# A change to a kernel

A Trainium2 kernel in raw Bass. Each change is traced through the code before it is run; then its result is given, and at the end why.

## The inputs

From the reference program:

~~~python
D_MODEL = 1024
BATCH = 1
SEQ = 256
DEPTH = 2
CHUNK = 64
EPS = 1e-6
POOL_WINDOWS = (2, 4, 8, 16)
POOL_GROUP = D_MODEL // 4
POOL_WIDTH = 4 * POOL_GROUP
SGU_LEN = 128
SGU_HEAD_DIM = 128
SGU_WIDTH = D_MODEL
SGU_HEADS = SGU_WIDTH // SGU_HEAD_DIM
GLA_HEADS = 4
GLA_KW = D_MODEL // 2
GLA_VW = D_MODEL
GLA_DK = GLA_KW // GLA_HEADS
GLA_DV = GLA_VW // GLA_HEADS
GLA_RANK = 16
GLA_TAU = 16.0
SB_HEAD_DIM = 128
SB_WIDTH = D_MODEL
SB_HEADS = SB_WIDTH // SB_HEAD_DIM
SB_QBLOCK = 128
EVEN_SIZES = (POOL_WIDTH, SGU_WIDTH, SGU_WIDTH, POOL_WIDTH + SGU_WIDTH)
ODD_SIZES = (GLA_KW, GLA_KW, GLA_VW, GLA_RANK, SB_WIDTH, SB_WIDTH, SB_WIDTH, GLA_VW + SB_WIDTH)
EVEN_IN = sum(EVEN_SIZES)
ODD_IN = sum(ODD_SIZES)
EVEN_MIX = POOL_WIDTH + SGU_WIDTH
ODD_MIX = GLA_VW + SB_WIDTH
N_EVEN = (DEPTH + 1) // 2
N_ODD = DEPTH // 2
DEPTH_2 = 1
MIX_WIDTH = D_MODEL
D_CONV = MIX_WIDTH // 2
D_SSM = MIX_WIDTH - D_CONV
CONV_HEAD_DIM = 64
CONV_HEADS = D_CONV // CONV_HEAD_DIM
def setup_inputs(seed=0):
    out = dict(first_inputs(seed))
    for name, value in second_inputs(seed + 1).items():
        if name != "x":
            out[name + "_2"] = value
    return out
def setup_inputs(seed=0):
    import zlib
    import numpy as np
    out = dict(_drawn_inputs(seed))
    spreads = {}
    factors = {'pool_scale': 4.191,
     'sgu_norm_g': 8.0,
     'sgu_b': 3.499,
     'gla_gate_b': 8.0,
     'gla_norm_g': 8.0,
     'ffn1_norm_2': 7.069,
     'lambda_re_2': 64.0,
     'lambda_im_2': 22.832,
     'log_dt_2': 26.8,
     'ssm_b_re_2': 32.608,
     'ssm_b_im_2': 33.008,
     'ssm_c_re_2': 34.808,
     'ssm_c_im_2': 32.248,
     'glu_b_2': 28.426,
     'out_norm_conv_2': 27.477,
     'out_norm_ssm_2': 24.925,
     'ffn2_norm_2': 8.0}
    for name, (base, spread) in spreads.items():
        noise = np.random.default_rng([zlib.crc32(name.encode()), seed]).standard_normal(out[name].shape)
        drawn = base * np.exp(spread * noise) if base else spread * noise
        out[name] = __import__('jax').numpy.asarray(drawn.astype(out[name].dtype))
    for name, factor in factors.items():
        out[name] = (out[name] * factor).astype(out[name].dtype)
    return out
~~~

## The kernel

This version passes the check below. Parts that the changes do not touch are left out, as marked.

~~~python
from contextlib import ExitStack
import numpy as np
import concourse.bass as bass
from concourse import mybir
F32 = mybir.dt.float32
F32R = mybir.dt.float32r
U32 = mybir.dt.uint32
I32 = mybir.dt.int32
ALU = mybir.AluOpType
ACT = mybir.ActivationFunctionType
MUL, ADD, SUB, MAX, MIN = ALU.mult, ALU.add, ALU.subtract, ALU.max, ALU.min
P = 128
T = 256
# ... lines 14 to 53 left out
    def wait_ge(self, sem, value):
        if value > self.seen.get(sem.name, 0):
            self.seen[sem.name] = value
            self.e.wait_ge(sem, value)
# ... lines 58 to 191 left out
def build(nc, I, out):
    ctx = ExitStack()
    with ctx:
        def sb(name, shape, dt=F32):
            return ctx.enter_context(nc.sbuf_tensor(name, shape, dt))
        def sem(name):
            return ctx.enter_context(nc.semaphore(name))
# ... lines 199 to 209 left out
        SQT = sb("SQT", [P, 8, T])
        RS = sb("RS", [P, 64])
# ... lines 212 to 219 left out
        pw = [ctx.enter_context(nc.psum_tensor(f"pw{i}", [P, 512], F32)) for i in range(4)]
        def ar(off, n):
            return AR[:, off:off + n]
        def v3(ap, a):
            return ap.rearrange("p (a n) -> p a n", a=a)
# ... lines 225 to 227 left out
        ones = cst[:, C_ONE:C_ONE + P]
# ... lines 229 to 255 left out
        def pack_loads(dma_start, a, s):
            r = 0
            for name, src, n in packs[a]:
                flat = src
                while len(flat.shape) > 1:
                    names = " ".join("abcd"[:len(flat.shape)])
# ... lines 262 to 272 left out
            return (s_adp, n) if m in ADA_PE else (s_ada, m + 1 - n)
        def slot(g):
            return ring[:, g % RING, :]
        s_ring = [sem(f"s_ring{i}") for i in range(RING)]
        def landed(g):
            return s_ring[g % RING], 16 * (g // RING + 1)
        def half_of(n):
            return 2 * main[n // 2] + n % 2
        d_id, d_cst, d_x = sem("d_id"), sem("d_cst"), sem("d_x")
        d_vec = [sem(f"d_vec{a}") for a in range(4)]
        n_vec = [16 * len(pk) for pk in packs[:3]] + [16 * (len(packs[3]) + 1)]
        d_sguw, d_sgub, d_glr, d_glw = sem("d_sguw"), sem("d_sgub"), sem("d_glr"), sem("d_glw")
        d_ssm = [sem(f"d_ssm{i}") for i in range(4)]
        s_dr = sem("s_dr")
        s_hi = sem("s_hi")
        s_lo = sem("s_lo")
        s_use = sem("s_use")
        s_ada = sem("s_ada")
        s_adp = sem("s_adp")
        s_mod = sem("s_mod")
        s_chk = sem("s_chk")
        s_gra = sem("s_gra")
        s_glt = sem("s_glt")
        s_silu = sem("s_silu")
        s_xr = sem("s_xr")
        s_gs = sem("s_gs")
        s_x2 = sem("s_x2")
        s_fill = sem("s_fill")
        s_bank = [sem(f"s_bank{i}") for i in range(4)]
        s_sil = sem("s_sil")
        s_lam = sem("s_lam")
        s_rr = sem("s_rr")
# ... lines 305 to 311 stand in the diff
        s_hl = sem("s_hl")
        s_x = sem("s_x")
        s_yh, s_yl = sem("s_yh"), sem("s_yl")
        s_acc = sem("s_acc")
        s_swt = sem("s_swt")
        s_pad = sem("s_pad")
        s_vsq = sem("s_vsq")
        s_vh = sem("s_vh")
        s_win = sem("s_win")
        s_zu = sem("s_zu")
        s_py = sem("s_py")
        s_sl = sem("s_sl")
        s_yf = sem("s_yf")
        s_pe = sem("s_pe")
        s_v, s_s, s_g = sem("s_v"), sem("s_s"), sem("s_g")
        s_dab, s_dmin, s_dln, s_dla = sem("s_dab"), sem("s_dmin"), sem("s_dln"), sem("s_dla")
        s_msk, s_bc, s_dd = sem("s_msk"), sem("s_bc"), sem("s_dd")
        s_ebl, s_e1, s_e2, s_e3 = sem("s_ebl"), sem("s_e1"), sem("s_e2"), sem("s_e3")
        s_kqe = sem("s_kqe")
        s_atm = sem("s_atm")
        s_st = sem("s_st")
        s_kea, s_ked = sem("s_kea"), sem("s_ked")
        s_sc = sem("s_sc")
        s_sp = sem("s_sp")
        s_spm = sem("s_spm")
        s_wm = sem("s_wm")
        s_sbo = sem("s_sbo")
        s_fg = sem("s_fg")
        s_co, s_sn, s_sm, s_cl = sem("s_co"), sem("s_sn"), sem("s_sm"), sem("s_cl")
        s_cm, s_cu, s_bk = sem("s_cm"), sem("s_cu"), sem("s_bk")
        s_tp, s_tz, s_tw = sem("s_tp"), sem("s_tz"), sem("s_tw")
# ... lines 343 to 394 left out
        CR = [v3(ar(14848 + 256 * i, 256), 4) for i in range(2)]
        BU = [v3(ar(15360 + 256 * i, 256), 16) for i in range(2)]
        CU = [v3(ar(15872 + 256 * i, 256), 16) for i in range(2)]
        XP = [ar(17408 + 1280 * i, 1280) for i in range(2)]
        DREP = ar(20128, 16)
        LC = v3(ar(20160, 16 * 12), 12)
        PW = [v3(ar(19968 + 80 * i, 80), 5) for i in range(2)]
        TX, TK = v3(ar(4096, 1024), 16), v3(ar(2048, 1024), 16)
        PS = [[ar(512 * i, 512) for i in range(4)], [ar(5120 + 512 * i, 512) for i in range(4)]]
        SH = [[v3(ar(7168 + 1024 * h + 512 * i, 512), 8) for i in range(2)] for h in range(2)]
        SY = [PS[h][2] for h in range(2)]
        UR, ZP = v3(ar(16384, 1024), 16), v3(ar(17408, 1032), 4)
        BG = [v3(ACC[:, 512 * i:512 * i + 512], 2) for i in range(2)]
        YCV, YS = v3(ar(18440, 1024), 4), v3(ar(19464, 1024), 4)
        OUT, FX = v3(ar(4096, 2048), 2), v3(ar(6144, 2048), 8)
        LA_, TH, _, SN, CN, LT1, LT2, LT3, CFR, CFI, LX1, LX2 = (LC[:, i, :] for i in range(12))
        XNW = ar(512 * 3, T)
        def fbuf(blk, m):
            return ar(512 * (blk % 4) + T * m, T)
        Y_EVEN, Y_ODD, Y_F1, Y_MIX, Y_F2 = 4, 12, 20, 31, 37
        Y_G0, Y_G1, Y_C0, Y_C1, Y_S0, Y_S1 = range(31, 37)
        y_user = {}
        for j in range(8):
            y_user[Y_EVEN + j], y_user[Y_ODD + j] = used(f"eo{j}"), used(f"oo{j}")
        for j in range(11):
            y_user[Y_F1 + j], y_user[Y_F2 + j] = used(f"f1d{j}"), used(f"f2d{j}")
        y_user[Y_C0], y_user[Y_C1], y_user[Y_S0], y_user[Y_S1] = (used(f"wo{j}") for j in range(4))
        y_user[Y_G0], y_user[Y_G1] = used("glu", 0), used("glu", 1)
        def y_free(i):
            return y_user[i - 3] if i >= 3 else (s_use, 0)
        L_EVEN, L_ODD, L_F1, L_MIX, L_F2 = range(5)
# ... lines 426 to 432 stand in the diff
            return (s_acc, 3 * L + q + 1) if q < 3 else used(TAIL[L])
        def urs(copy, j, quadrants):
            pb = v3(pw[place[f"wu{j}"]][:, :], 2).rearrange("p m (c s) -> p m c s", s=4)
            to = UR[:, 8 * j:8 * j + 8, :].rearrange("p (m q) c -> p m q c", q=4)
            for q in quadrants:
                for b in range(4):
                    last = copy(to[32 * b:32 * b + 32, :, q, :], pb[32 * q:32 * q + 32, :, :, 3 - b])
            return last
        full, gone, place = {}, {"ada0": (s_mod, 1), "ada1": (s_mod, 3)}, {}
        block = ctx.enter_context(nc.Block())
        @block.tensor
        def _(eng):
            p = Eng(eng, s_pe)
            side = Side()
            bank_n, fill_n, order = [0] * 4, [0], [0, 1, 2, 3]
            bank_free = [()] * 4
            cur = [0]
            def open_(name, until=None, hold=False):
                b = order.pop(0)
                if not hold:
                    order.append(b)
                for mark in bank_free[b]:
                    p.wait_ge(*mark)
                if until is None:
                    bank_n[b] += 1
                    until = (s_bank[b], bank_n[b])
                bank_free[b] = until if isinstance(until, list) else [until]
                gone[name] = bank_free[b][0]
                place[name] = b
                return pw[b]
            def back(name):
# ... lines 464 to 469 left out
            def mm(o, a, b, start=True, stop=True):
                return eng.matmul(o, a, b, start=start, stop=stop, skip_group_check=True)
            def mm3(o, a, b, start, stop):
                mm(o, a[0], b[0], start, False)
                mm(o, a[0], b[1], False, False)
                return mm(o, a[1], b[0], False, stop)
            def warm(n, name):
                pb = open_(name, (s_fill, fill_n[0] + 1))
                for _ in range(n):
                    last = mm(pb[:, 0:P], ident, ones)
                close(last, name)
            def ada(key):
                for what, c in plan.get(key, ()):
                    if what == "sum":
                        pb = open_(f"ada{c}", (s_chk, c - 1), True)
                        p.wait_ge(*ada_done(8 * c + 7))
                        for j in range(4):
                            last = mm(v3(pb[32 * j:32 * j + 32, 0:T], 8), ones[:, 0:32],
# ... lines 488 to 501 left out
            def hpair(L, k, sl=slice(0, T)):
                p.wait_ge(s_hl, 8 * L + k + 1)
                return hh[:, k, sl], hl[:, k, sl]
            def mm3s(L, k, outs, stationary, start, stop):
                p.wait_ge(s_hh, 8 * L + k + 1)
                for i, (o, a) in enumerate(zip(outs, stationary)):
                    mm(o, a[0], hh[:, k, :], start[i], False)
                    mm(o, a[1], hh[:, k, :], False, False)
                p.wait_ge(s_hl, 8 * L + k + 1)
                for o, a in zip(outs, stationary):
                    last = mm(o, a[0], hl[:, k, :], False, stop)
                return last
            def cols_T(L, name, until=None):
                k, a = unit(name)
                pb = open_(name, until)
                for half in range(2):
                    H, Lo = piece(2 * k + half, a)
                    for kk in range(4):
                        last = mm3s(L, 4 * half + kk, [pb[:, 0:T], pb[:, T:2 * T]],
                                    [(H[:, kk, m * P:m * P + P], Lo[:, kk, m * P:m * P + P]) for m in range(2)],
                                    (half == 0 and kk == 0, False), half == 1 and kk == 3)
                    last.then_inc(s_use, 1)
                full[name] = used(name)
            def cols_N(L, name):
                k, a = unit(name)
                pb = open_(name)
                for half in range(2):
                    H, Lo = piece(2 * k + half, a)
                    for kk in range(4):
                        hk = 4 * half + kk
                        p.wait_ge(s_hh, 8 * L + hk + 1)
                        for m in range(2):
                            mm(pb[:, m * T:m * T + T], hh[:, hk, m * P:m * P + P], H[:, kk, :],
                               half == 0 and kk == 0 and m == 0, False)
                            mm(pb[:, m * T:m * T + T], hh[:, hk, m * P:m * P + P], Lo[:, kk, :], False, False)
                        p.wait_ge(s_hl, 8 * L + hk + 1)
                        for m in range(2):
                            last = mm(pb[:, m * T:m * T + T], hl[:, hk, m * P:m * P + P], H[:, kk, :], False,
                                      half == 1 and kk == 3)
                    last.then_inc(s_use, 1)
                full[name] = used(name)
# ... lines 543 to 551 stand in the diff
                pb = open_(name, until, hold)
                p.wait_ge(s_r, z)
                for m in range(2):
                    last = mm(pb[:, m * P:m * P + P], RS[:, c + m:c + m + 1].to_broadcast([P, P]), ident)
                close(last, name)
            def out_rows(L, name, i, first, last_, tail=None, mid=None):
                k, a = unit(name)
                if first and L > 0:
                    p.wait_ge(s_x, X_FIN[L - 1] + 8)
                p.wait_ge(s_yl, i + 1)
                def product(W, h, n):
                    sl = slice(n * P, n * P + P)
                    return mm3(pacc[:, n, :], (W[0][:, 0, sl], W[1][:, 0, sl]), (YH[:, i % 3, h, :], YL[:, i % 3, h, :]),
                               first and h == 0 and n % 2 == 0, last_ and h == 1)
                if tail is not None:
                    W = [piece(2 * k + h, a) for h in range(2)]
                    for q in range(4):
                        for h in range(2):
                            for n in (2 * q, 2 * q + 1):
                                last = product(W[h], h, n)
                            if h == 1 and q < 3:
                                last.then_inc(s_acc, 1)
                            elif q == 3:
                                last.then_inc(s_use, 1)
                            tail(q, h)
                    return
                for h in range(2):
                    W = piece(2 * k + h, a)
                    for n in range(8):
                        last = product(W, h, n)
                    last.then_inc(s_use, 1)
                    if mid is not None and h == 0:
                        mid()
            def finish(L, weights=None):
# ... lines 586 to 592 stand in the diff
                        st["pb"] = open_(f"fin{L}", None, True)
                    if weights is not None and q >= 2 and h == 0:
# ... lines 595 to 602 stand in the diff
                return tail
            def norm_mod(L, z):
                ada("tail " + TAIL[L - 1])
                back(f"fin{L - 1}")
                if L >= L_MIX:
                    warm(5, f"warm{L}a")
                spread(f"r{L}", 0, z, (s_u, 8 * L + 8), True)
                warm(4, f"warm{L}b")
                back(f"r{L}")
            n0, n1, n2, n3 = pack_n
            def ada_half(m):
                c, g = m // 8, 2 * ada_units[m // 2] + m % 2
                p.wait_ge(s_silu, 1)
                p.wait_ge(*landed(g))
                for j in range(8):
                    last = mm(pacc[:, j, c * P:c * P + P], slot(g)[:, j * P:j * P + P],
                              SIL[:, m % 8:m % 8 + 1].to_broadcast([P, P]), m == 1 and j % 2 == 0, False)
                last.then_inc(s_adp, 1)
            def ada_sum(c, js, name):
                for j in js:
                    last = mm(pacc[:, j, c * P:c * P + P], (ACC, ACC2)[c][:, j * P:j * P + P], ones, False, True)
                close(last, name)
            p.wait_ge(d_id, 16)
            p.wait_ge(d_vec[0], n_vec[0])
            pb = open_("vc0")
            close(eng.transpose(pb[:, 0:n0], VR[0:n0, 0, :], ident[0:n0, 0:n0]), "vc0")
            ada_half(1)
            ada_half(3)
            def turn(x, name):
                for q in range(4):
                    pb = open_(f"{name}{q}")
# ... lines 634 to 664 left out
            for j in range(4):
                cols_N(L_EVEN, f"v{j}")
# ... lines 667 to 672 left out
            for j in range(4):
                cols_T(L_EVEN, f"a{j}")
            for j in range(4):
                cols_T(L_EVEN, f"u{j}")
            p.wait_ge(s_vh, 2)
            p.wait_ge(s_swt, 1)
            for q in range(4):
                pb = open_(f"z{q}")
                for m in range(2):
                    h = 2 * q + m
                    for n in range(2):
                        last = mm(pb[:, m * T + n * P:m * T + n * P + P], VV[:, n, h * P:h * P + P], swT[:, h, :])
                close(last, f"z{q}")
            for j in EORD:
# ... lines 687 to 704 left out
                cols_T(L_EVEN, f"eg{j}")
            for j in range(8):
                out_rows(L_EVEN, f"eo{j}", Y_EVEN + j, j == 0, j == 7, finish(L_EVEN) if j == 7 else None)
            norm_mod(L_ODD, 2)
            cols_T(L_ODD, "qk0")
            pb = open_("gl")
            p.wait_ge(s_grl, 1)
            for k in range(8):
                last = mm3(pb[0:16, 0:T], (GRH[:, k, :], GRL[:, k, :]), hpair(L_ODD, k), k == 0, k == 7)
            close(last, "gl")
            cols_T(L_ODD, "qk1")
# ... lines 716 to 719 left out
            for m in range(2):
                for q in range(2):
                    last = mm(lws[q][:, m * T:m * T + T], GLW[q][:, m * P:m * P + P], GLT[q])
                    if m == 1:
                        close(last, f"lw{q}")
            for j in range(2, 4):
                cols_T(L_ODD, f"qk{j}")
            for j in range(4):
                cols_N(L_ODD, f"gv{j}")
            p.wait_ge(s_kqe, 3)
            for blk in range(2):
                pb = open_(f"at{blk}")
                for h in range(4):
                    t0 = h * T + blk * P
                    mm(pb[:, h * P:h * P + P], T2[:, t0:t0 + P], GQ[:, t0:t0 + P])
                for h in range(4):
                    t0 = h * T + blk * P
                    last = mm(pb[0:64, h * P + 64:h * P + P], T3[:, t0:t0 + 64], GQ[:, t0 + 64:t0 + P])
                close(last, f"at{blk}")
            gates = iter(range(8))
            cols_T(L_ODD, f"og{next(gates)}")
# ... lines 741 to 746 left out
            cols_T(L_ODD, f"og{next(gates)}")
            p.wait_ge(*gone["kt"])
            p.wait_ge(*gone["gv3"])
            for q in range(2):
                pb = open_(f"st{q}", (s_st, 2 * q + 2))
                for m in range(2):
                    h = 2 * q + m
                    last = mm(pb[:, m * T:m * T + T], KT[:, h, :], GV[:, 0, h * T:h * T + T])
                close(last, f"st{q}")
            cols_T(L_ODD, f"og{next(gates)}")
# ... lines 757 to 760 left out
            for h in range(4):
                pb = open_(f"yc{h}")
                for v in range(2):
                    vs = slice(h * T + v * P, h * T + v * P + P)
                    for blk in range(2):
                        mm(pb[:, v * T + blk * P:v * T + blk * P + P], GV[:, blk, vs], AT[:, blk, h, :],
                           v == 0 and blk == 0, blk == 0)
                    last = mm(pb[:, v * T + P:v * T + T], ST[:, h, v * P:v * P + P], QS[:, h, :], False, True)
                close(last, f"yc{h}")
            cols_T(L_ODD, f"og{next(gates)}")
            cols_T(L_ODD, f"og{next(gates)}")
            pb = open_("gs")
            p.wait_ge(s_sq, 16)
            for e in range(2):
                for j in range(4):
                    mm(pb[32 * j:32 * j + 32, 0:T], ones[:, 0:32], SQT[:, 2 * j + e, :], e == 0, e == 1).then_inc(s_sqr, 1)
            sqr_n[0] += 8
            full["gs"] = (s_sqr, sqr_n[0])
            cols_T(L_ODD, f"og{next(gates)}")
            grs = [open_(f"gr{m}", None, True) for m in range(2)]
            p.wait_ge(s_r, 3)
            for q in range(2):
                if q == 1:
                    p.wait_ge(s_gra, 2)
                for m in range(2):
                    r = slice(64 * q + 32 * m, 64 * q + 32 * m + 1)
                    close(mm(grs[m][:, q * T:q * T + T], ones[r, :], SQT[r, 0, :]), f"gr{q}{m}")
# ... lines 788 to 790 left out
                cols_T(L_ODD, f"og{next(gates)}")
            for j in range(4):
                cols_N(L_ODD, f"sv{j}")
            def scores(h):
                pb = open_(f"sc{h}", None, True)
                mm(pb[:, 0:256], SK_[:, h, 0:128], SQ_[:, h, :])
                close(mm(pb[:, 256:384], SK_[:, h, 128:256], SQ_[:, h, 128:256], False, True), f"sc{h}")
            def weights(h):
                pb, sp = pw[place[f"sc{h}"]], SBP[h % 2]
                p.wait_ge(s_spm, 2 * h + 2)
                mm(pb[:, 0:256], negU, sp[:, 0:256], False, False)
                mm(pb[:, 128:256], negones, sp[:, 256:384], False, False)
                close(mm(pb[:, 256:384], negU, sp[:, 256:384], False, True), f"sw_{h}")
                back(f"sc{h}")
            def outs(h, pb):
                o, w = pb[:, (h % 2) * T:(h % 2) * T + T], SBE[h % 2]
                p.wait_ge(s_wm, 2 * h + 2)
                mm(o, SV_[:, 0, h * P:h * P + P], w[:, 0:256], h % 2 == 0, False)
                mm(o[:, 128:256], SV_[:, 1, h * P:h * P + P], w[:, 256:384], False, True).then_inc(s_sbo, 1)
            cols_T(L_ODD, "sq0")
            cols_T(L_ODD, "sk0")
            p.wait_ge(*gone["sv3"])
            for q in range(4):
# ... lines 814 to 817 left out
                if q < 3:
                    cols_T(L_ODD, f"sq{q + 1}")
                else:
                    out_rows(L_ODD, "oo0", Y_ODD, True, False)
                weights(2 * q)
                weights(2 * q + 1)
                if q < 3:
                    cols_T(L_ODD, f"sk{q + 1}")
                else:
                    out_rows(L_ODD, "oo1", Y_ODD + 1, False, False)
# ... lines 828 to 832 left out
            for j in range(2, 8):
                out_rows(L_ODD, f"oo{j}", Y_ODD + j, False, j == 7, finish(L_ODD, FG2) if j == 7 else None)
            def s5_weights():
# ... lines 836 to 856 left out
                for q in range(4):
                    for i in range(2):
                        for m in range(4):
                            last = mm(pb[32 * m:32 * m + 32, q * P:q * P + P], BK[i][:, 4 * q + m, :],
# ... lines 861 to 890 left out
            back("fin1")
# ... lines 892 to 899 left out
            ffn(L_F1, "f1", Y_F1)
            side.flush()
            norm_mod(L_MIX, 5)
            def s5_in(h):
# ... lines 904 to 910 left out
                for i in range(2):
                    for n in range(8):
                        last = mm(bks[i][:, 64 * n:64 * n + 64], BIN[h][i][:, n, :], UR[:, 8 * h + n, :], n == 0, True)
                    close(last, f"si{h}{i}")
            def s5_out(h):
# ... lines 916 to 918 left out
                for q in range(4):
                    for a in range(2):
                        n = 8 * h + 4 * a + q
                        mm(pb[64 * a:64 * a + 64, P * q:P * q + P], UR[:, n, :], TOEP[:, n, :], q == 0, False)
                p.wait_ge(s_shz, 1)
                for i in range(2):
                    p.wait_ge(s_sta, 2 * h + i + 1)
                    for q in range(4):
                        for a in range(2):
                            last = mm(pb[64 * a:64 * a + 64, P * q:P * q + P], SH[h][i][:, 4 * a + q, :],
                                      CL[i][:, 8 * h + 4 * a + q, 32:160], False, i == 1)
                close(last, f"sy{h}")
            def s5_turn(h):
                bks = [open_(f"yt{h}{a}") for a in range(2)]
                p.wait_ge(*gone[f"sy{h}"])
                for a in range(2):
                    r = slice(64 * a, 64 * a + 64)
                    for j in range(4):
                        last = eng.transpose(bks[a][:, 64 * j:64 * j + 64], SY[h][r, P * j:P * j + P], ident[r, r])
                    close(last, f"yt{h}{a}")
            side.rate = 0
            for j in range(2):
                cols_T(L_MIX, f"wu{j}", [(s_ura, j + 1), (s_urd, j + 1)])
            s5_in(0)
            cols_T(L_MIX, "wc0")
            s5_in(1)
            cols_T(L_MIX, "wv0")
            s5_out(0)
            cols_T(L_MIX, "wb0")
            s5_turn(0)
            cols_T(L_MIX, "wc1")
            s5_out(1)
            cols_T(L_MIX, "wv1")
            s5_turn(1)
            cols_T(L_MIX, "wb1")
            k, a = unit("glu")
            bks = [open_(f"gu{i}") for i in range(2)]
            for half in range(2):
                H, Lo = piece(2 * k + half, a)
                i = Y_G0 + half
                p.wait_ge(s_yl, i + 1)
                for n in range(4):
                    for kk in range(2):
                        sl = slice(n * P, n * P + P)
                        last = mm3(bks[n // 2][:, (n % 2) * T:(n % 2) * T + T], (H[:, kk, sl], Lo[:, kk, sl]),
                                   (YH[:, i % 3, kk, :], YL[:, i % 3, kk, :]), half == 0 and kk == 0 and n % 2 == 0,
                                   half == 1 and kk == 1)
                    if half == 1 and n == 2:
                        spread("cr", 0, 6)
                last.then_inc(s_use, 1)
# ... lines 969 to 981 stand in the diff
            out_rows(L_MIX, "wo1", Y_C1, False, False)
            out_rows(L_MIX, "wo2", Y_S0, False, False)
            out_rows(L_MIX, "wo3", Y_S1, False, True, finish(L_MIX))
            norm_mod(L_F2, 8)
            ffn(L_F2, "f2", Y_F2)
            back("fin4")
            warm(5, "warm5")
            for m in range(2):
                for q in range(2):
                    pb = open_(f"o{m}{q}")
                    for kk in range(4):
                        k = 4 * q + kk
                        p.wait_ge(s_fx, k + 1)
                        last = eng.transpose(pb[:, kk * P:kk * P + P], FX[:, k, m * P:m * P + P], ident)
                    close(last, f"o{m}{q}")
            assert cur[0] == len(main)
        @block.scalar
        def _(eng):
            s = Eng(eng, s_s)
            side = Side()
            cut_n, cur = [0], [0]
            def act(dst, src, func=ACT.Copy, **kw):
                return eng.activation(dst, src, func, **kw)
            def cut(n):
                while cut_n[0] < NPIECE and cut_n[0] <= n + AHEAD_H:
                    i = cut_n[0]
                    cut_n[0] += 1
                    s.wait_ge(s_use, i - NH + 1)
                    s.wait_ge(*landed(half_of(i)))
                    act(WH[:, i % NH, :], slot(half_of(i))).then_inc(s_hi, 1)
            def unit(name):
# ... lines 1013 to 1032 left out
            def modulate(L, sh, ks=range(8)):
                for k in ks:
# ... lines 1035 to 1037 left out
                    act(hh[:, k, :], SQT[:, k, :], ACT.Identity, bias=sh[:, k:k + 1]).then_inc(s_hh, 1)
            def squares(L, ns=range(8)):
                for n in ns:
                    s.wait_ge(s_x, X_FIN[L] + n + 1)
                    act(SQT[:, n, :], xT[:, n, :], ACT.Square).then_inc(s_sq, 1)
# ... lines 1043 to 1059 left out
            for q in range(4):
                evac(f"xr{q}", SQT[:, 2 * q:2 * q + 2, :], src=v3(pw[place[f"xr{q}"]][:, :], 2))
            evac("dt", DTC, src=pw[place["dt"]][:, 0:16], func=ACT.Exp)
            s.wait_ge(s_gs, 1)
            for k in range(8):
                s.wait_ge(*gone[f"xr{k // 2}"])
                act(SQT[:, k, :], SQT[:, k, :], scale=GS[:, k:k + 1]).then_inc(s_u, 1)
# ... lines 1067 to 1071 left out
            modulate(L_EVEN, M0[:, 0:8], range(4))
            cut(1 - AHEAD_H)
            s.wait_ge(*gone["ada1"])
            modulate(L_EVEN, M0[:, 0:8], range(4, 8))
# ... lines 1076 to 1123 left out
            squares(L_EVEN)
            cut_on(L_EVEN)
            modulate(L_ODD, M1[:, 0:8])
            eng.preload_act_table_set("natural_log_exp_and_others")
            def decay():
# ... lines 1129 to 1142 left out
                act(EBL.unsqueeze(2), BC[:, :, 63:64], ACT.Exp, scale=1.0 / 16).then_inc(s_ebl, 1)
# ... lines 1144 to 1180 left out
            s.wait_ge(s_hl, 8 * L_ODD + 8)
            for n in range(8):
                s.wait_ge(*gone[f"yc{n // 2}"])
                act(SQT[:, n, :], YC[:, n, :], ACT.Square).then_inc(s_sq, 1)
# ... lines 1185 to 1204 left out
            def weights(h):
# ... lines 1206 to 1211 left out
            for q in range(4):
# ... lines 1213 to 1221 left out
                weights(2 * q)
                weights(2 * q + 1)
# ... lines 1224 to 1231 left out
            squares(L_ODD)
            cut_on(L_ODD)
            eng.preload_act_table_set("silu_and_others")
            def zeros(off, n):
                act(ar(off, n), one_c.to_broadcast([P, n]), scale=0.0).then_inc(s_tz, 1)
            def s5_prep():
# ... lines 1238 to 1244 left out
                for i in range(2):
                    s.wait_ge(d_ssm[2 + i], 16)
                    act(CM[i].rearrange("p (m e n) -> p m e n", m=4, e=2),
                        CR[i].unsqueeze(2).to_broadcast([P, 4, 2, 64])).then_inc(s_cm, 1)
                yield from idle(5)
                for i in range(2):
                    s.wait_ge(*full[f"ct{i}"])
                    pb = pw[place[f"ct{i}"]][:, :].rearrange("p (a e n) -> p a e n", a=16, e=2)
                    for e in range(2):
                        r = slice(64 * e, 64 * e + 64)
# ... lines 1255 to 1281 left out
                act(MK, RS[:, 32:48].unsqueeze(2).to_broadcast([P, 16, 64]), ACT.Exp, scale=4.0).then_inc(s_mk, 1)
# ... lines 1283 to 1300 left out
            def ffn(tag, y0, n0):
                for blk in range(12):
                    if blk < 11:
# ... lines 1304 to 1307 left out
                        elif blk == 3 and tag == "f1":
                            s.wait_ge(s_x, X_FIN[L_F1])
# ... lines 1310 to 1316 left out
            modulate(L_F1, M2[:, 0:8], range(4))
            evac("xnew", XNW, src=pw[place["xnew"]][:, 0:T])
            modulate(L_F1, M2[:, 0:8], range(4, 8))
# ... lines 1320 to 1322 left out
            squares(L_F1)
            cut_on(L_F1)
            side.flush()
            modulate(L_MIX, M2[:, 24:32])
            def win(nm, mid=None):
                pieces(nm)
                if mid is not None:
# ... lines 1330 to 1349 left out
            def gelu(h, part):
                e = f2(SQT[:, 4 + 2 * h:6 + 2 * h, :])
                if part == 0:
                    s.wait_ge(s_hl, 8 * L_MIX + 8)
# ... lines 1354 to 1368 left out
            def conv_squares(j):
                s.wait_ge(s_hl, 8 * L_MIX + 8)
                s.wait_ge(s_cv, j + 1)
                for n in (2 * j, 2 * j + 1):
                    act(SQT[:, n, :], YCV[:, n, :], ACT.Square).then_inc(s_sq, 1)
# ... lines 1374 to 1392 left out
            for n in range(4):
                s.wait_ge(s_glu, n + 1)
                act(SQT[:, 4 + n, :], YS[:, n, :], ACT.Square).then_inc(s_sq, 1)
# ... lines 1396 to 1400 left out
            squares(L_MIX)
            cut_on(L_MIX)
            modulate(L_F2, M2[:, 48:56])
# ... lines 1404 to 1407 left out
            squares(L_F2, range(2))
            times_norm(range(2))
            squares(L_F2, range(2, 4))
            times_norm(range(2, 4))
            squares(L_F2, range(4, 8))
# ... lines 1413 to 1419 left out
        def _(eng):
# ... lines 1421 to 1459 left out
            def pieces(name, mid=None):
                k, todo = unit(name), len(plan.get(name, ()))
                for h in range(2):
# ... lines 1463 to 1468 left out
                    if h == 0 and mid is not None:
# ... lines 1470 to 1473 left out
            def rsqrt(dst, src, scale, w, t, bank=None, signal=True, eps=EPS):
                a = ts(t, src, scale * R_S, eps * R_S, MUL, ADD)
                if bank is None:
# ... lines 1477 to 1486 left out
                v.wait_ge(*v.step(stt(out=w, in0=t, scalar=R_C1, in1=w, op0=SUB, op1=MUL, reverse0=True)))
                v.wait_ge(*v.step(tt(t, w, dst, MUL)))
                v.wait_ge(*v.step(stt(out=w, in0=t, scalar=R_Q1, in1=t, op0=SUB, op1=MUL)))
                last = stt(out=dst, in0=w, scalar=R_Q2, in1=dst, op0=ADD, op1=MUL)
                if signal:
                    last.then_inc(s_r, 1)
                    r_n[0] += 1
                    return s_r, r_n[0]
                return v.step(last)
            r_n = [0]
            def norm(L):
                pb = pw[place[f"fin{L}"]]
                v.wait_ge(*full[f"fin{L}"])
                return rsqrt(RS[:, 0:2], pb[:, 0:256:128], 1.0 / D, RS[:, 2:4], RS[:, 4:6], f"fin{L}")
            def mod_cols(c, m, gname, goff=0):
                v.wait_ge(s_hl, 8 * mods[0])
                v.wait_ge(*gone[f"ada{c + 1}"])
                v.wait_ge(*v.step(stt(out=GS, in0=m[:, 8:16], scalar=1.0, in1=col(gname, goff, 8), op0=ADD, op1=MUL)))
                v.wait_ge(*gone[f"ada{c}"])
            mods = [0]
            def modulate(L, m):
                mods[0] += 1
                rb = pw[place[f"r{L}"]][:, 0:T]
                v.wait_ge(*full[f"r{L}"])
                for k in range(9):
                    if k < 8:
                        stt(out=SQT[:, k, :], in0=xT[:, k, :], scalar=GS[:, k:k + 1], in1=rb,
                            op0=MUL, op1=MUL).then_inc(s_u, 1)
                    if k > 0:
                        q = k - 1
                        v.wait_ge(s_hh, 8 * L + q + 1)
# ... lines 1518 to 1536 stand in the diff
                tt(MOD[:, to:to + n].unsqueeze(2), pacc[:, j0:j0 + n, c * P:c * P + 1],
                   col("ada_b", to, n).unsqueeze(2), ADD).then_inc(s_mod, 1)
            def first_lows(ks):
                for k in ks:
                    v.wait_ge(s_hh, k + 1)
                    stt(out=hl[:, k, :], in0=SQT[:, k, :], scalar=M0[:, k:k + 1], in1=hh[:, k, :].bitcast(F32),
                        op0=ADD, op1=SUB).then_inc(s_hl, 1)
            n0, n1, n2, n3 = pack_n
            v.wait_ge(*full["vc0"])
            eng.tensor_copy(VC[:, 0:n0], pw[place["vc0"]][:, 0:n0]).then_inc(s_bank[place["vc0"]], 1)
            v.wait_ge(s_sil, 2)
            v.wait_ge(*v.step(ts(sil_e, sil_e, 1.0, None, ADD)))
            v.wait_ge(*v.step(eng.reciprocal(sil_e, sil_e)))
            v.step(tt(SIL[:, 8:16], sil_e[:, 8:16], col("cond", 0, 8), MUL))
            tt(SIL[:, 0:8], sil_e[:, 0:8], col("c", 0, 8), MUL).then_inc(s_silu, 1)
            v.wait_ge(s_silu, 1)
            ada("p0")
            v.wait_ge(s_x2, 2)
            rsqrt(RS[:, 0:2], RS[:, 6:8], 1.0 / D, RS[:, 2:4], RS[:, 4:6])
            ada("p1")
            v.wait_ge(*full["vc1"])
            eng.tensor_copy(VC[:, n0:n0 + n1 + n2 + n3], pw[place["vc1"]][:, 0:n1 + n2 + n3]).then_inc(
                s_bank[place["vc1"]], 1)
            v.wait_ge(d_vec[3], n_vec[3])
            eng.tensor_copy(DTR.rearrange("p (e n) -> p e n", e=2),
                            AR[0:16, 2688:2690].unsqueeze(2).to_broadcast([16, 2, 64])).then_inc(s_lam, 1)
            ada("p2")
            v.wait_ge(*gone["vc1"])
            first_add(0, 8, 0, 8, "ada0")
            v.wait_ge(*gone["ada0"])
            stt(out=GS, in0=M0[:, 8:16], scalar=1.0, in1=col("norm_g", 0, 8), op0=ADD, op1=MUL).then_inc(s_gs, 1)
# ... lines 1568 to 1590 left out
            def windows():
# ... lines 1592 to 1595 left out
                for g, w in enumerate((2, 4, 8, 16)):
                    dst = (S1, S2)[g % 2]
                    half = w // 2
                    for c in range(2 * g, 8, 2):
                        r = slice(c, c + 2)
# ... lines 1601 to 1625 left out
            for q in range(4):
                pb = pw[place[f"z{q}"]]
                v.wait_ge(*full[f"z{q}"])
                for m in range(2):
                    h = 2 * q + m
                    a = stt(out=v3(TMP[m][:, 0:T], 2), in0=v3(pb[:, m * T:m * T + T], 2), scalar=col("sgu_norm_g", h),
                            in1=bB[:, h * P:h * P + P].unsqueeze(1).to_broadcast([P, 2, P]), op0=MUL, op1=ADD)
# ... lines 1633 to 1670 left out
            update(L_EVEN, M0[:, 16:24])
            norm(L_EVEN)
            ada("tail eo7")
            mod_cols(3, M1, "norm_g", 8)
            modulate(L_ODD, M1[:, 0:8])
            def decay():
# ... lines 1677 to 1693 left out
                tt(T3.rearrange("p (c n) -> p c n", n=64), BC[:, :, 63:64].to_broadcast([P, 16, 64]), BC,
# ... lines 1695 to 1719 left out
            tt(KE[:, :, 0:64], T3.rearrange("p (h n) -> p h n", h=4)[:, :, 0:64],
               EBH[:, :, 1:2].to_broadcast([P, 4, 64]), MUL).then_inc(s_ked, 1)
            tt(QS[:, :, 64:P], GQ.rearrange("p (h n) -> p h n", h=4)[:, :, P + 64:T],
               EBH[:, :, 2:3].to_broadcast([P, 4, 64]), MUL).then_inc(s_ked, 1)
            pieces(f"og{next(gates)}")
            pieces(f"og{next(gates)}")
            for q in range(2):
                pb = pw[place[f"st{q}"]]
                v.wait_ge(*full[f"st{q}"])
# ... lines 1729 to 1734 left out
            rsqrt(SQT[:, 0, :], pw[place["gs"]][:, 0:T], 1.0 / 256, SQT[:, 1, :], SQT[:, 2, :], "gs")
# ... lines 1736 to 1749 left out
                            v.wait_ge(*gone[f"gr{m}"])
                        v.wait_ge(*gone[f"og{n // 2}"])
                        b = tt(GT[:, n, :], GT[:, n, :], YC[:, n, :], MUL)
                    b.then_inc(s_yf, 1)
                pieces(f"og{next(gates)}")
            for j in range(4):
                pieces(f"sv{j}")
            def scores(h):
                v.wait_ge(s_sc, h + 1)
                v.wait_ge(s_sbo, h - 1)
                stt(out=SBP[h % 2], in0=pw[place[f"sc{h}"]][:, 0:384], scalar=0.0, in1=SBE[h % 2],
                    op0=MAX, op1=ADD).then_inc(s_sp, 1)
            pieces("sq0")
            pieces("sk0")
            for q in range(4):
                if q == 3:
                    for j in range(3):
                        ylow(Y_ODD + j, f2(GT[:, 2 * j:2 * j + 2, :]))
                scores(2 * q)
                scores(2 * q + 1)
                pieces(f"sq{q + 1}" if q < 3 else "oo0")
                pieces(f"sk{q + 1}" if q < 3 else "oo1")
                j = 4 + q
                g2 = f2(GT[:, 2 * j:2 * j + 2, :])
                v.wait_ge(*full[f"so{q}"])
                v.wait_ge(*gone[f"og{j}"])
                tt(g2, g2, pw[place[f"so{q}"]][:, :], MUL).then_inc(s_bank[place[f"so{q}"]], 1)
            v.step(ts(FG2[:, :, 0:1], fg.unsqueeze(2), 0.0, 1.0, MUL, ADD))
            tt(FG2[:, :, 1:2], fg.unsqueeze(2), fg.unsqueeze(2), MUL).then_inc(s_fg, 1)
            for j in range(2, 8):
                if j + 1 < 8:
                    ylow(Y_ODD + j + 1, f2(GT[:, 2 * j + 2:2 * j + 4, :]))
                pieces(f"oo{j}")
            v.wait_ge(*gone["ada5"])
            update(L_ODD, M1[:, 16:24])
            pm = pw[place["fin1"]][:, 0:256:64].rearrange("p (m e) -> p m e", e=2)
            mod_cols(6, M2[:, 0:24], "ffn1_norm")
            v.wait_ge(*v.step(tt(GS, GS, fg, MUL)))
            v.wait_ge(*full["fin1"])
            t4, d4, w4 = RS[:, 0:4], RS[:, 8:12], RS[:, 4:8]
            v.step(ts(t4[:, 0:2].unsqueeze(2), pm[:, :, 0:1], R_S / D, R_S * EPS, MUL, ADD))
            v.wait_ge(*v.step(ts(t4[:, 2:4].unsqueeze(2), pm[:, :, 1:2], R_S / D, None, MUL)))
            a = stt(out=t4[:, 2:4], in0=t4[:, 0:2], scalar=EPS, in1=t4[:, 2:4], op0=MUL, op1=ADD)
            a.then_inc(s_bank[place["fin1"]], 1)
            v.wait_ge(*gone["fin1"])
            newton(d4, w4, t4)
            ada("tail oo7")
            modulate(L_F1, M2[:, 0:8])
            def update_x():
                v.wait_ge(*gone["xnew"])
                v.wait_ge(s_hl, 8 * L_F1 + 8)
                for k in range(8):
                    stt(out=xT[:, k, :], in0=xT[:, k, :], scalar=fg[:, k:k + 1], in1=XNW,
                        op0=MUL, op1=MUL).then_inc(s_x, 1)
                    if k % 2 == 1:
                        yield
            def s5_coefs():
                lre, lim = col("lam_re", 0, 16), col("lam_im", 0, 16)
                v.wait_ge(*v.step(tt(TH, lim, DTC, MUL)))
                v.wait_ge(*v.step(ts(LT1, TH, 1.0 / TWO_PI, MAGIC, MUL, ADD)))
                v.wait_ge(*v.step(ts(LT1, LT1, MAGIC, None, SUB)))
                v.wait_ge(*v.step(stt(out=TH, in0=LT1, scalar=-TP_HI, in1=TH, op0=MUL, op1=ADD)))
                v.wait_ge(*v.step(stt(out=TH, in0=LT1, scalar=-TP_LO, in1=TH, op0=MUL, op1=ADD)))
                ts(TH, TH, float(np.pi), -float(np.pi), MIN, MAX).then_inc(s_co, 1)
                yield
                yield
                v.wait_ge(s_sn, 2)
                v.wait_ge(s_rr, 1)
                R, Q = PW
                eng.memset(R[:, 0, :], 1.0)
                v.step(eng.memset(Q[:, 0, :], 0.0))
# ... lines 1821 to 1845 left out
            def products(out_, a, pa, b, pb, op, t, done):
                out_ = out_.rearrange("p a (t n) -> p t a n", t=t)
                shape = [P, t, 16, 16]
                x, y = (XP[i][:, 0:256 * t].rearrange("p (t a n) -> p t a n", t=t, a=16) for i in range(2))
                v.step(tt(x, a.unsqueeze(1).to_broadcast(shape), pa.unsqueeze(3).to_broadcast(shape), MUL))
                yield from idle(2)
                m = v.step(tt(y, b.unsqueeze(1).to_broadcast(shape), pb.unsqueeze(3).to_broadcast(shape), MUL))
                yield from idle(2)
                v.wait_ge(*m)
                for e in range(2):
                    r = slice(64 * e, 64 * e + 64)
# ... lines 1857 to 1861 left out
            def s5_weights():
                R, Q = PW
                bd = lambda x: x.unsqueeze(2).to_broadcast([P, 16, 16])
# ... lines 1865 to 1886 left out
            def s5_tables():
                v.wait_ge(*v.step(tt(TX, tvec.rearrange("p (c s) -> p s c", s=4)[:, 0:1, :].to_broadcast([P, 16, 64]),
                                     TH.unsqueeze(2).to_broadcast([P, 16, 64]), MUL)))
# ... lines 1890 to 1899 left out
            def s5_skip():
                x = v3(XP[0][:, 0:512], 16)
                v.wait_ge(s_dr, 1)
                v.wait_ge(*v.step(tt(x, cst[:, C_I32:C_I32 + 32].unsqueeze(1).to_broadcast([P, 16, 32]),
                                     DREP.unsqueeze(2).to_broadcast([P, 16, 32]), MUL)))
# ... lines 1905 to 1907 left out
                for b in range(4):
                    r = slice(32 * b, 32 * b + 32)
# ... lines 1910 to 1931 left out
            update(L_F1, HG)
            side.flush()
            mod_cols(9, M2[:, 24:48], "mix_norm")
            norm(L_F1)
            ada("tail f1d10")
            modulate(L_MIX, M2[:, 24:32])
# ... lines 1938 to 1967 left out
            def s5_states(h):
# ... lines 1969 to 2004 left out
                early = slice(0, 63)
# ... lines 2006 to 2018 left out
            def gelu(h):
                y, e = f2(YS[:, 2 * h:2 * h + 2, :]), f2(SQT[:, 4 + 2 * h:6 + 2 * h, :])
# ... lines 2021 to 2030 left out
            def win(nm, mid=None):
                pieces(nm)
                if mid is not None:
# ... lines 2034 to 2092 left out
            update(L_MIX, M2[:, 40:48])
            mod_cols(12, M2[:, 48:72], "ffn2_norm")
            norm(L_MIX)
            modulate(L_F2, M2[:, 48:56])
            ffn("f2", Y_F2, 22)
            half_gate(14, M2[:, 64:72])
            update(L_F2, HG)
            z = norm(L_F2)
# ... lines 2101 to 2106 left out
        def _(eng):
# ... lines 2108 to 2116 left out
            eng.dma_start(bB, I["sgu_b"].rearrange("o h t -> o (h t)").to_broadcast([P, 1024])).then_inc(d_sgub, 16)
# ... lines 2118 to 2178 left out
def kernel(**inputs):
# ... lines 2180 to 2185 left out
    for name, a in given.items():
        arrays[f"in_{name}"] = a
        aps[name] = nc.dram_tensor(f"in_{name}", a.shape, mybir.dt.from_np(a.dtype), kind="ExternalInput").ap()
# ... lines 2189 to 2192 left out
~~~

## The check

Each version is built for the chip and then run in the instruction-level simulator with its race detector on. The run must end, and the outputs must be finite and agree with the reference within bounds. A version can fail by a data race, a semaphore race, a deadlock, NaN or inf, wrong values, a read of memory that it has not written, or a refusal by the build. The simulator fills memory that was never written with NaN and refuses most reads of bytes that still belong to an earlier tile.

## Change 1, to the kernel above

~~~diff
--- before.py
+++ after.py
@@ -305,7 +305,6 @@
         s_grh, s_grl = sem("s_grh"), sem("s_grl")
         s_sq = sem("s_sq")
         s_sqr = sem("s_sqr")
-        s_sqa = sem("s_sqa")
         s_r = sem("s_r")
         s_u = sem("s_u")
         s_hh = sem("s_hh")
@@ -426,7 +425,6 @@
         LAST_H = [None, "eg3", "sk3", "f1u10", "wb1"]
         X_FIN = {L_EVEN: 0, L_ODD: 8, L_F1: 24, L_MIX: 32, L_F2: 40}
         SQ_FIN = {L_EVEN: 0, L_ODD: 16, L_F1: 24, L_MIX: 40, L_F2: 48}
-        SQA_FIN = {L_EVEN: 0, L_F1: 3, L_MIX: 6, L_F2: 9}
         OUTS = {L_EVEN: "eo", L_ODD: "oo", L_F1: "f1d", L_MIX: "wo", L_F2: "f2d"}
         TAIL = {L_EVEN: "eo7", L_ODD: "oo7", L_F1: "f1d10", L_MIX: "wo3", L_F2: "f2d10"}
         def acc_done(L, q):
@@ -543,9 +541,10 @@
             sqr_n = [0]
             def stats(pb, w, i, at, first, stop):
                 p.wait_ge(s_sq, at + 1)
-                n = pb.shape[1] // 2
                 for m in range(2):
-                    last = mm(pb[:, n * m:n * m + n], SQT[:, i, m * P:m * P + P], w, first and m == 0, stop)
+                    for r in (slice(0, 64), slice(64, P)):
+                        last = mm(pb[r, P * m:P * m + 64], SQT[:, i, P * m + r.start:P * m + r.stop], w,
+                                  first and m == 0, stop)
                 last.then_inc(s_sqr, 1)
                 sqr_n[0] += 1
             def spread(name, c, z, until=None, hold=False):
@@ -586,7 +585,7 @@
                 st = {}
                 def sums(q):
                     for k in (2 * q, 2 * q + 1):
-                        w = ones if weights is None else weights[:, k, :].unsqueeze(2).to_broadcast([P, 2, 64])
+                        w = ones[:, 0:64] if weights is None else weights[:, k, :].unsqueeze(2).to_broadcast([P, 2, 32])
                         stats(st["pb"][:, 0:256], w, k, SQ_FIN[L] + k, k == 0, k == 7)
                 def tail(q, h):
                     if q == 0 and h == 0:
@@ -595,8 +594,8 @@
                         sums(q - 2)
                     if q == 3 and h == 1:
                         if weights is None:
-                            p.wait_ge(s_sqa, SQA_FIN[L] + 3)
-                            stats(st["pb"][:, 0:256], ones, 0, SQ_FIN[L] + 3, True, False)
+                            sums(0)
+                            sums(1)
                         sums(2)
                         sums(3)
                         full[f"fin{L}"] = (s_sqr, sqr_n[0])
@@ -969,13 +968,13 @@
                 if half == 0:
                     pb = open_("cs")
                     for n in range(4):
-                        stats(pb[:, 0:256], ones, n, 32 + n, n == 0, n == 3)
+                        stats(pb[:, 0:256], ones[:, 0:64], n, 32 + n, n == 0, n == 3)
                     full["cs"] = (s_sqr, sqr_n[0])
             full["gu0"] = full["gu1"] = used("glu")
             def ssm_sums():
                 pb = open_("ss")
                 for n in range(4):
-                    stats(pb[:, 0:256], ones, 4 + n, 36 + n, n == 0, n == 3)
+                    stats(pb[:, 0:256], ones[:, 0:64], 4 + n, 36 + n, n == 0, n == 3)
                 full["ss"] = (s_sqr, sqr_n[0])
             out_rows(L_MIX, "wo0", Y_C0, True, False, mid=ssm_sums)
             spread("sr", 0, 7)
@@ -1518,19 +1517,12 @@
                         stt(out=hl[:, q, :], in0=SQT[:, q, :], scalar=m[:, q:q + 1], in1=hh[:, q, :].bitcast(F32),
                             op0=ADD, op1=SUB).then_inc(s_hl, 1)
             def update(L, g):
-                def add_squares(n):
-                    v.wait_ge(s_sqa, SQA_FIN[L] + n - 1)
-                    v.wait_ge(s_sq, SQ_FIN[L] + n + 1)
-                    tt(SQT[:, 0, :], SQT[:, 0, :], SQT[:, n, :], ADD).then_inc(s_sqa, 1)
                 for q in range(4):
                     v.wait_ge(*acc_done(L, q))
                     v.wait_ge(s_x, X_FIN[L])
                     for n in (2 * q, 2 * q + 1):
                         stt(out=xT[:, n, :], in0=pacc[:, n, :], scalar=g[:, n:n + 1], in1=xT[:, n, :],
                             op0=MUL, op1=ADD).then_inc(s_x, 1)
-                    if L != L_ODD and q < 2:
-                        for n in ((1,), (2, 3))[q]:
-                            add_squares(n)
                 v.wait_ge(s_x, X_FIN[L] + 8)
             def first_add(c, to, j0, n, name):
                 v.wait_ge(*full[name])
~~~

### Trace

1. The hunks in order.
- Semaphores: `s_sqa` is removed.
- Constants: `SQA_FIN` is removed.
- `stats`: output `[P, n]` per `m` with n = 128 becomes two outputs `pb[r, P*m:P*m+64]`, with `r` = 0:64 and 64:128. Stationary is 64 columns of `SQT`. Moving operand must be 64 wide.
- `finish.sums`: `w` becomes `ones[:, 0:64]`, or `weights[:, k, :]` broadcast to `[P, 2, 32]`.
- `tail`: the wait on `s_sqa` and the single pre-added stats call become `sums(0)`, `sums(1)`.
- "cs" and "ss": `ones[:, 0:64]`.
- `update` on Vector: `add_squares` and its waits on `s_sqa` and `s_sq` are removed.

2. Are the new matmul operands legal? For m=1, r=64:128, the stationary is `SQT[:, i, 192:256]`, 128 x 64. Moving is 128 x 64. Output is `pb[64:128, 128:192]`, 64 x 64. The output starts at partition 64, an allowed column position, and `s5_out` already writes `pb[64 * a:64 * a + 64, ...]`. The row mapping holds: token P*m + r.start + j lands on partition r.start + j, as before. `[P, 2, 32]` has 64 elements, equal to the output. Closed.

3. Do the start flags clear a partial sum? `first and m == 0` is true twice per first call: r=0:64 clears quadrants 0 and 1, r=64:128 clears quadrants 2 and 3. The Trainium skill's PSUM page says `first_mm` clears the 2 KiB bank only on the quadrants written. The second start therefore leaves the first half's bits set. m=1 has start false and finds clear bits in columns 128:192, so it overwrites; k=1..7 accumulate. Closed by those quadrant boundaries.

4. Does the increment cover all four matmuls? `last.then_inc(s_sqr, 1)` sits on the m=1, r=64:128 one. The TensorE page says matmuls complete in program order, so that increment covers the other three. `sqr_n[0]` still grows by one per call, and `full[f"fin{L}"] = (s_sqr, sqr_n[0])` follows the count: for weights None it is 8 calls per L where the older form had one plus `sums(2)`, `sums(3)`, i.e. 5. The printed readers take the value from `full`.

5. Can `sums(0)` and `sums(1)` in `tail(3, 1)` block? For L_F1, k=0 waits `s_sq` >= 25 and k=3 waits >= 28. `squares(L_F1)` signals n after `s_x` >= 24 + n + 1, and `update` supplies that after `acc_done(L, q)`. For q=0..2 that is `s_acc`, incremented by TensorE earlier in the same out_rows. For q=3 it is `used(TAIL[L])`, whose last increment is issued before `tail(3, 1)`. No cycle arises. k=7 was waited for at the same spot already.

6. Does removing `add_squares` expose `SQT`? Scalar alone now writes `SQT[:, 0, :]` between `squares` and the sums. Later `modulate` on Vector overwrites `SQT` after `v.wait_ge(*full[f"r{L}"])`. That spread is queued on TensorE behind the sums, and `norm` has waited on `full[f"fin{L}"]`. The `s_sq` wait that left is therefore replaced by a wait that follows all reads. No printed use of `s_sqa` remains.

7. Who reads the outputs? `norm(L)` reads `pb[:, 0:256:128]`, columns 0 and 128. For L_EVEN, L_F1, L_MIX and L_F2 the sums fill 0:64 and 128:192, so both columns hold full sums on all 128 partitions. The readers of "cs" and "ss" are left out; m=0 and m=1 still begin at columns 0 and 128.

8. The L_ODD reader is different:
`pm = pw[place["fin1"]][:, 0:256:64].rearrange("p (m e) -> p m e", e=2)`.
The columns read are 0, 64, 128, 192, so (m=0,e=0)=0, (0,1)=64, (1,0)=128, (1,1)=192. Does the new layout fill them? With `weights` = `FG2`, `[P, 2, 32]` puts e=0 at offsets 0:32 and e=1 at 32:64 of each output. For m=0, e=0 is in columns 0:32 and e=1 in 32:64; for m=1, 128:160 and 160:192. Columns 64:128 and 192:256 are written by no matmul of this group. Before the change `[P, 2, 64]` placed e=1 at 64:128 and 192:256, matching the stride of 64. The `pm` line is not in the diff.

9. What is in columns 64 and 192? `open_("fin1", None, True)` takes one of the four `pw` banks from rotation, each used many times before by wide tiles (`cols_T` and `cols_N` fill all 512 columns). The start flag clears bits and not data, so an earlier tile's values remain there. They are initialized memory of the same tensor, not never-written bytes. The previous write precedes the fin1 matmuls on TensorE, and Vector waits `full["fin1"]`, so the read is ordered and no race follows.

10. Is the value used? `ts(t4[:, 2:4].unsqueeze(2), pm[:, :, 1:2], R_S / D, None, MUL)`, then `in0=t4[:, 0:2], scalar=EPS ... op1=ADD`, then `newton(d4, w4, t4)`. So `t4[:, 2:4]` should be the mean of fg² x² plus a small term, and it is now a scaled stale number. It is the combined final-norm and ffn-norm statistic ahead of `modulate(L_F1, ...)`. Every token's scale in that half goes wrong. The arithmetic may meet a negative stale value; the seed lines of `newton` are left out, so whether NaN appears is not decided. Wrong finite scales are the direct consequence.

11. Weighing: steps 2 to 7 find legal operands, sound flags, no cycle and no lost ordering. Step 8 is certain on every schedule: the e=1 statistic is written at columns 32 and 160 and read at 64 and 192. The forecast is wrong values, with NaN from a negative stale argument the second possibility.

Verdict before the run: it gives wrong values (chance of passing: 3 in 100).

### Result

The version produced NaN or inf.

~~~text
NonfiniteError: RS has 36 nan elements, 7.03125%
~~~

## Trying a fix

Step 8 found it. 36 NaNs are 7.03125% of 512 elements, the size of a four-column slice of `RS` such as `t4`; steps 9 and 10 lead stale bank values into `newton`. The `pm` reader must take e=1 from columns 32 and 160, keeping the 64-wide sums.

~~~diff
--- before.py
+++ after.py
@@ -1775,5 +1775,5 @@
             v.wait_ge(*gone["ada5"])
             update(L_ODD, M1[:, 16:24])
-            pm = pw[place["fin1"]][:, 0:256:64].rearrange("p (m e) -> p m e", e=2)
+            pm = v3(pw[place["fin1"]][:, 0:256], 2)
             mod_cols(6, M2[:, 0:24], "ffn1_norm")
             v.wait_ge(*v.step(tt(GS, GS, fg, MUL)))
@@ -1781,5 +1781,5 @@
             t4, d4, w4 = RS[:, 0:4], RS[:, 8:12], RS[:, 4:8]
             v.step(ts(t4[:, 0:2].unsqueeze(2), pm[:, :, 0:1], R_S / D, R_S * EPS, MUL, ADD))
-            v.wait_ge(*v.step(ts(t4[:, 2:4].unsqueeze(2), pm[:, :, 1:2], R_S / D, None, MUL)))
+            v.wait_ge(*v.step(ts(t4[:, 2:4].unsqueeze(2), pm[:, :, 32:33], R_S / D, None, MUL)))
             a = stt(out=t4[:, 2:4], in0=t4[:, 0:2], scalar=EPS, in1=t4[:, 2:4], op0=MUL, op1=ADD)
             a.then_inc(s_bank[place["fin1"]], 1)
~~~

The view is `[P, 2, 128]`, so `pm[:, :, 0:1]` reads columns 0 and 128 and `pm[:, :, 32:33]` reads 32 and 160, all written by the `FG2` sums. Shapes, waits and increments stay as they were. `norm` reads columns that remain valid. The remaining risk is a left-out reader of `cs` or `ss` with another offset, or an ordering fault after `L_ODD` that the NaN hid. A pass is the likelier outcome. Chance of passing: 88 in 100.

The patched version passed the check.

The run confirms that with columns 32 and 160 as the e=1 source the outputs are finite and within bounds; the patched version was not run on a chip. The patch cures the fault: `pm` now reads what the `FG2` sums write. It adds no wait and gives up no part of the change, as the 64-wide products and the removal of `s_sqa` stay. The two hunks depend on each other and were tested together.

## Why change 1 failed

The rule comes from the code: a strided reader must use the columns that the matmuls write. Before the change, `[P, 2, 64]` put e=1 at 64:128 and 192:256, which the stride of 64 in `pm` matched. The Trainium skill's PSUM page adds that `first_mm` clears bits and not data, so a chip would also read stale values there; whether it meets NaN or merely wrong values is not run.

The trace in hindsight. Steps 8 and 9 found the real fault. Step 10 and the ranking in step 11 chose the wrong symptom. Step 10 says "Wrong finite scales are the direct consequence", although its preceding sentence allows that a stale value may be negative. It left the NaN question undecided, yet finite values were ranked first without a check of the sign of the stale data, which would have to be harmless on all 128 partitions in both columns.

The printed code pointed the other way. The banks in rotation have held products from `cols_T` and `cols_N`, the tiles that step 9 cites, and nothing printed keeps those values from being negative. The argument goes to `newton`, which stands where `norm` calls `rsqrt` for the other layers; by that place it is an inverse square root (inferred, as its seed lines are left out). With 256 stale arguments, one bad value is enough, and a NaN on the way is met before any output is compared.

The words "in that half" in step 10 are true of the half `t4[:, 2:4]`, not of half the tokens: the e=1 columns serve m=0 and m=1, so both halves of the tokens are affected.

To carry over. When a change narrows or repacks what matmuls write in a PSUM bank, list the columns of every reader, strided ones included. If a stale column feeds a reciprocal square root, rank NaN above wrong values, since leftover signed data may be negative.
